# A change to a kernel

A Trainium2 kernel in raw Bass. Each change is traced through the code before it is run; then its result is given, and at the end why.

## The inputs

From the reference program:

~~~python
D_MODEL = 1024
BATCH = 1
SEQ = 256
DEPTH = 2
GRID_W = 64
CTX_LEN = 256
HEAD_DIM = 64
EPS = 1e-6
NEG = -1e30
FOURIER_WIDTH = D_MODEL // 2
FOURIER_GROUPS = 4
FOURIER_GROUP_CH = FOURIER_WIDTH // FOURIER_GROUPS
WIN_Q_HEADS = (D_MODEL // 2) // HEAD_DIM
WIN_KV_HEADS = 2
WIN_RADIUS = 128
WIN_BLOCK = 128
EV_IN_WIDTH = FOURIER_WIDTH + (WIN_Q_HEADS + 2 * WIN_KV_HEADS) * HEAD_DIM
EV_OUT_WIDTH = FOURIER_WIDTH + WIN_Q_HEADS * HEAD_DIM
NA_HEADS = D_MODEL // HEAD_DIM
NA_KH = 8
NA_KW = 16
ROPE_THETA = 10000.0
ROPE_FREQS = HEAD_DIM // 4
D_FF = ((8 * D_MODEL // 3 + 255) // 256) * 256
N_EVEN = (DEPTH + 1) // 2
N_ODD = DEPTH // 2
DEPTH_2 = 1
N_META = 16
D_HY = 512
HY_GROUPS = 8
HY_SHORT = 3
HY_EMB = 33
HY_BANDS = (HY_EMB - 1) // 2
HY_FFN = 64
HY_TARGET = 1e-2
HY_DECAY_HI = 0.3
HY_DECAY_LO = 1.5
D_RG = 1024
RG_HEADS = 8
RG_HEAD_DIM = D_RG // RG_HEADS
RG_CONV = 4
RG_C = 8.0
PEER_HEADS = 8
N_KEYS = 128
N_EXPERTS = N_KEYS * N_KEYS
D_KEY = 256
def setup_inputs(seed=0):
    out = dict(first_inputs(seed))
    for name, value in second_inputs(seed + 1).items():
        if name != "x":
            out[name + "_2"] = value
    return out
def setup_inputs(seed=0):
    import zlib
    import numpy as np
    out = dict(_drawn_inputs(seed))
    spreads = {}
    factors = {'norm1_g': 5.924,
     'norm2_g': 3.662,
     'ev_q_norm': 8.0,
     'ev_k_norm': 8.0,
     'ev_sink': 8.0,
     'od_q_norm': 8.0,
     'od_k_norm': 8.0,
     'od_rel_bias': 8.0,
     'g_final_2': 24.985,
     'b_gate_2': 54.832,
     'hy_freq_2': 37.477,
     'rg_gate_b_2': 200.0,
     'g_ffn_2': 200.0,
     'meta_2': 8.0,
     'g_mix_2': 8.0,
     'hy_conv_b_2': 8.0,
     'hy_w1_2': 2.699,
     'hy_b1_2': 2.699,
     'hy_w2_2': 2.814,
     'hy_b2_2': 3.702,
     'hy_w3_2': 2.704,
     'hy_b3_2': 3.581,
     'rg_conv_b_2': 64.0,
     'rg_gate_w_2': 18.192,
     'rg_lambda_2': 60.672}
    for name, (base, spread) in spreads.items():
        noise = np.random.default_rng([zlib.crc32(name.encode()), seed]).standard_normal(out[name].shape)
        drawn = base * np.exp(spread * noise) if base else spread * noise
        out[name] = __import__('jax').numpy.asarray(drawn.astype(out[name].dtype))
    for name, factor in factors.items():
        out[name] = (out[name] * factor).astype(out[name].dtype)
    return out
~~~

## The kernel

This version passes the check below. Parts that the changes do not touch are left out, as marked.

~~~python
from contextlib import ExitStack
import numpy as np
import concourse.bass as bass
from concourse import mybir
F32 = mybir.dt.float32
F32R = mybir.dt.float32r
U32 = mybir.dt.uint32
ALU = mybir.AluOpType
ACT = mybir.ActivationFunctionType
AX = mybir.AxisListType.X
P = 128
D = 1024
DC = D // P
L = 256
C = 256
T = L + C
QT = L // P
FF = 2816
FC = FF // P
HD = 64
EPS = 1e-6
NEG = -1e30
META = 16
LT = META + L
HY = 512
HC = HY // P
RC = 8
EMB = 33
HF = 64
FQ = 384
TTW = [128, 128, LT - 256]
KEYS = 128
AHEAD = 21
PH = 8
TOPK = 16
RING = 6
# ... lines 37 to 43 stand in the diff
          ("od_in", 24), ("ada1b", 32), ("od_out", 8), ("ffn_gu1", 2 * FC), ("ffn_d1", FC),
          ("w_in2a", 16), ("rg_gate0", 2), ("w_in2b", 12), ("w_in2c", 6), ("rg_gate1", 2), ("w_in2d", 10), ("rg_out", 8),
          ("hy_out", 4), ("w_out2", 8), ("wq", 16), ("peer0", AHEAD), ("peer", 2 * KEYS - AHEAD)]
SLOT = {}
_at = 0
for _n, _c in STREAM:
    SLOT[_n] = _at
    _at += _c
NSLOTS = _at
SPLIT = ("ev_in", "ffn_gu0", "ffn_d0", "od_in", "ffn_gu1", "ffn_d1", "w_in2a", "w_in2b", "w_in2c", "w_in2d", "peer")
ORD = {}
KIND = []
_n = [0, 0]
for _name, _c in STREAM:
    _k = _name in SPLIT
    ORD[_name] = _n[_k]
    for _i in range(_c):
        KIND.append((_k, _n[_k], _name, _i))
        _n[_k] += 1
TILES = [("ev_in", 10), ("ev_out", 8), ("ffn_gu0", 2 * FC), ("ffn_d0", 8), ("od_in", 24), ("od_out", 8),
         ("ffn_gu1", 2 * FC), ("ffn_d1", 8), ("w_in2a", 16), ("rg_gate0", 16), ("w_in2b", 12),
         ("w_in2c", 6), ("rg_gate1", 16), ("w_in2d", 10), ("rg_out", 8), ("hy_out", 8), ("w_out2", 8), ("wq", 16), ("peer0", AHEAD)]
TILE = {}
_at = 0
for _n, _c in TILES:
    TILE[_n] = _at
    _at += _c
PARAMS = [("c", 16), ("ada_b", 96), ("n1g", 16), ("n2g", 16), ("gmix", 8), ("gffn", 8), ("qkg", 4),
          ("sink", 8), ("hcw", 36), ("hcb", 12), ("hskip", 4), ("rcw", 64), ("rcb", 16), ("rgb", 32),
          ("rlam", 16), ("bgate", 16), ("hyb", 4)]
MIX = [(_n, _j) for _n in ("w_in2a", "w_in2b", "w_in2c", "w_in2d") for _j in range(dict(TILES)[_n])]
PAR = {}
_at = 0
for _n, _c in PARAMS:
    PAR[_n] = _at
    _at += _c
NPAR = _at
X0 = 0
H0 = 4096
V10 = 8192
P0 = 12288
SQ0 = 20480
R0 = 26624
SQ10, R10 = 24576, 25600
DFTE0 = 29184
MASKE0 = 30720
BIAS0 = 26624
ATT0 = 34816
COS0 = 40960
SIN0 = 41472
MASKO0 = 41984
SMALL0 = 42496
PR0 = 0
NP0 = 9792
N0 = 11968
RAW0 = 16320
PARTA0, PARTB0, PARTC0 = 30608, 38144, 42496
SQB0 = 14144
XC0, RG0, IG0, TG0, HFW0 = (14144 + 2176 * _i for _i in range(5))
FILT0 = 25024
HID0 = 26448
KF0 = 27536
KS0 = 32768
FCOS0 = 35840
FSIN0 = 36992
ICOS0 = 38144
ISIN0 = 38960
U0 = 14144
VX0 = 17408
UT0 = 18496
UF0 = KS0
YF0 = 0
YT0 = UT0
RGATE0 = 25024
MT0 = 14144
HR0 = 40320
# ... lines 120 to 125 stand in the diff
GF0 = 2048
FS0 = 3072
Q0, S0, S20, TS0, TI0, TIF0 = 0, 6144, 10240, 14336, 14848, 15360
CD0, CD20, CS0, CI0 = 15872, 19968, 24064, 24320
CH0, CL0, CHF0, CLF0, EQ0, EQ20 = 24576, 24832, 25088, 25344, 25600, 27648
E1F0, E2F0, GV0, GM0 = 29696, 29952, 30208, 30464
TAIL0 = 32768
SMALLS = [("ident", 128), ("ones", 128), ("block", 128), ("perm", 128), ("iota", 128), ("iota16", 16),
          ("pick", 12), ("strip", 4)]
SM = {}
_at = 0
for _n, _c in SMALLS:
    SM[_n] = _at
    _at += _c
NSM = _at
PAR0 = SMALL0 + NSM
MOD0 = PAR0 + NPAR
GA0 = MOD0 + 192
CS_0 = GA0 + 64
ST0 = CS_0 + DC * CONDW
RS0 = ST0 + 256
SP0 = RS0 + 512
NSMALL = SP0 + 96 - SMALL0
ATT = [dict(pairs=4, qt=4), dict(pairs=8, qt=2)]
UNITS = 32
PAIRS = UNITS // 2
def ada_strip(k, half):
    return (2 * k + k // 4 % 2) % 4 ^ half
def build(nc, t, out):
    with ExitStack() as ctx:
        small_zone = ctx.enter_context(nc.sbuf_tensor("small_zone", [P, NSMALL], F32))
        ring = ctx.enter_context(nc.sbuf_tensor("weight_ring", [P, RING * 1024], F32))
        with nc.sbuf_tensor("main_zone", [P, TAIL0], F32) as main_zone:
            with nc.sbuf_tensor("tail_zone", [P, SMALL0 - TAIL0], F32) as tail_zone:
                pass
        with nc.sbuf_tensor("residual_place", [P, H0], F32):
            with nc.sbuf_tensor("act_parts", [P, 2 * DC * T], F32R) as act_parts:
                with nc.sbuf_tensor("ffn_hidden_parts", [P, 2 * FC * T], F32R) as ffn_hidden_parts:
                    with nc.sbuf_tensor("first_w_parts", [P, PARTS * 2 * 1024], F32R) as first_w_parts:
                        pass
        with nc.sbuf_tensor("mixer_rows_place", [P, NP0], F32):
# ... lines 167 to 189 left out
        bank = [ctx.enter_context(nc.psum_tensor(f"bank{i}", [P, 512], F32)) for i in range(8)]
        def sem(name):
            return ctx.enter_context(nc.semaphore(name))
        def view(at, *dims, parts=P):
            n = int(np.prod(dims))
            if at >= SMALL0:
                v = small_zone[0:parts, at - SMALL0:at - SMALL0 + n]
            elif at >= TAIL0:
                assert at + n <= SMALL0
                v = tail_zone[0:parts, at - TAIL0:at - TAIL0 + n]
            else:
                assert at + n <= TAIL0
                v = main_zone[0:parts, at:at + n]
            if len(dims) == 2:
                return v.rearrange("p (a b) -> p a b", a=dims[0])
            if len(dims) == 3:
                return v.rearrange("p (a b c) -> p a b c", a=dims[0], b=dims[1])
            if len(dims) == 4:
                return v.rearrange("p (a b c d) -> p a b c d", a=dims[0], b=dims[1], c=dims[2])
            return v
# ... lines 210 to 213 left out
        ident, ones, block64, perm, iota = (small(n) for n in ("ident", "ones", "block", "perm", "iota"))
# ... lines 215 to 270 left out
        act_chain = sem("act_chain")
        dve_chain = sem("dve_chain")
        pool_chain = sem("pool_chain")
        hres_ready = sem("second_residual_ready")
        vx_ready = sem("hyena_product_ready")
        ut_ready = sem("hyena_input_transposed")
        ut_copied = sem("hyena_input_copied")
        hid_ready = sem("filter_hidden_ready")
        hid_arg = sem("filter_argument_ready")
        hid_sin = sem("filter_sine_ready")
        bias_row = sem("filter_bias_row_ready")
        scanned = sem("rg_scanned")
        filt_ready = sem("filter_taps_ready")
        filt_read = sem("filter_taps_read")
        filt_sums = sem("filter_sums_ready")
        dft_ready = sem("dft_ready")
        dft_copied = sem("dft_copied")
        spec_ready = sem("spectrum_ready")
        conv_ready = sem("long_conv_ready")
        hyena_done = sem("hyena_done")
        xc_ready = sem("rg_conv_ready")
        logs_ready = sem("rg_logs_ready")
        decay_ready = sem("rg_decay_ready")
        ratio_ready = sem("rg_ratio_ready")
        mult_ready = sem("rg_mult_ready")
        lam_exp = sem("lambda_exp_ready")
        lam_neg = sem("lambda_neg_ready")
        yr_ready = sem("rg_output_ready")
        merged = sem("merged_ready")
        ks_ready = sem("key_scores_ready")
        ks_copied = sem("key_scores_copied")
        cs_sub = sem("candidate_scores_shifted")
        cs_exp = sem("candidate_scores_exp")
        picks_ready = sem("picks_ready")
        picks_t = sem("picks_transposed")
        picks_copied = sem("picks_copied")
        oh1 = sem("first_one_hot_ready")
        oh2 = sem("second_one_hot_ready")
        keys_staged = sem("first_keys_staged")
        gate_psum = sem("expert_gates_summed")
        gate_copied = sem("expert_gates_copied")
# ... lines 312 to 317 stand in the diff
        parts_begun = sem("expert_blocks_begun")
        w_hi = sem("weight_high_parts")
        w_lo = sem("weight_low_parts")
        a_full = sem("activations_gated")
        a_hi = sem("activation_high_parts")
        eu_ready = sem("expert_products_ready")
        gelu_ready = sem("expert_gelu_ready")
        ea_ready = sem("expert_activations_ready")
        ev_used = sem("expert_activations_used")
        acc_ready = sem("expert_sum_ready")
        ysq_ready = sem("final_squares_ready")
        yvar_ready = sem("final_var_ready")
        ystd_ready = sem("final_std_ready")
        out_ready = sem("out_ready")
        out_done = sem("out_done")
        X = view(X0, DC, T)
        H = view(H0, DC, T)
        HR = view(HR0, DC, LT)
        N2 = view(N20, DC, L)
        raw = view(P0, DC, T)
        gate_act = view(COS0, 2, T)
        TERMS = ((0, 0), (0, 1), (1, 0))
        rstd = view(RS0, T)
        MOD = view(MOD0, 2, 48, 2)
        GA = view(GA0, 2, 2, DC, 2)
        cond = view(CS_0, DC, CONDW)
        ada_cols = [bank[7][:, 0:32], bank[7][:, 0:96], bank[7][:, 0:64]]
        ada_sums = [view(R0 + 1024, 2, 512), view(R0 + 1024, 2, 512), view(SQ10, 2, 512)]
        ADA_BANKS = [(0, 1), (6, 7), (6, 7)]
        PR = view(PR0, 44, LT)
        norms = [
            dict(src=X, n=T, out=H, sq=view(SQ0, DC, T), layer=0, which=0),
            dict(src=X, n=T, out=H, sq=view(SQ0, DC, T), layer=0, which=1),
            dict(src=X, n=T, out=H, sq=view(H0, DC, T), layer=1, which=0),
            dict(src=X[:, :, 0:L], n=L, out=H[:, :, 0:L], sq=view(SQ0, DC, L), layer=1, which=1),
            dict(src=HR, n=LT, out=view(RAW0, DC, LT), sq=view(SQB0, DC, LT), gain="gmix"),
            dict(src=HR[:, :, META:LT], n=L, out=N2, sq=view(SQB0, DC, L), gain="gffn"),
        ]
        BEFORE = {1: "ev_out", 2: "ffn_d0", 3: "od_out", 5: "w_out2"}
        def squared(k, c):
            return sum(DC if j in BEFORE else 1 for j in range(k)) + (c + 1 if k in BEFORE else 1)
# ... lines 359 to 366 left out
        bias = [[view(BIAS0 + (2 * qt + g) * 8 * L, 8, L) for g in range(2)] for qt in range(QT)]
        mask_o = view(MASKO0, QT, L)
        stat = view(ST0, 4, 2 * UNITS)
# ... lines 370 to 386 left out
        def _(sp):
# ... lines 388 to 401 left out
            while s < NSLOTS:
# ... lines 403 to 411 left out
                with sp.Fori(0, run // RING) as i:
                    for j in range(RING):
                        sp.wait_ge(sem_, i * RING + (v + j))
                        src = t["stream"][bass.ds(i * RING + (s + j), 1), :, :].rearrange("a p n -> p (a n)")
                        r = (s + j) % RING
                        sp.dma_start(ring[:, r * 1024:(r + 1) * 1024], src).then_inc(landed[r], 16)
# ... lines 418 to 423 left out
        def _(pe):
            def weights(s, i=None):
                v = 16 * (s // RING + 1)
                pe.wait_ge(landed[s % RING], v if i is None else i * 16 + v)
                return ring[:, (s % RING) * 1024:(s % RING + 1) * 1024].rearrange("p (k m) -> p k m", k=8)
            def bank_of(n, i=None):
                if n >= LB:
                    pe.wait_ge(tile_free, n - LB + 1 if i is None else i * RING + (n - LB + 1))
                return bank[n % LB]
            def project(name, count, rhs, w, start=0, until=None, normed_by=None):
                s0, n0 = SLOT[name], TILE[name]
                def tile(j, i=None):
                    wb = weights(s0 + j, i)
                    o = bank_of(n0 + j, i)
                    for k in range(DC):
                        if j == 0 and normed_by is not None:
# ... lines 440 to 449 left out
                if rounds >= 2:
                    with pe.Fori(0, rounds) as i:
# ... lines 452 to 509 left out
            def project_and_sum(name, rhs, w, k, phase=None):
                for m in range(DC):
                    project(name, DC, rhs, w, m, m + 1)
                    if m == 0 and phase is not None:
# ... lines 514 to 621 left out
            def split_block(n, i=None, parts=None):
                pe.wait_ge(w_lo, n + 1 if i is None else i * RING + (n + 1))
                return (fwp if parts is None else parts)[n % PARTS].rearrange("p h (k m) -> p h k m", k=DC)
# ... lines 625 to 636 left out
            def gate_up(l, w):
                name = f"ffn_gu{l}"
                rounds = 2 * FC // RING
                with pe.Fori(0, rounds) as i:
# ... lines 641 to 713 left out
            def dft(n):
                kind, f = n // 3, n % 3
                src = [ut, ut, ks[:, 0], ks[:, 1]][kind]
# ... lines 717 to 720 left out
                for tt in range(3):
                    mm = pe.matmul(bank[4 + k % 2][:, :], table[0:TTW[tt], tt, f * P:(f + 1) * P],
                                   src[0:TTW[tt], tt, :], start=(tt == 0), stop=(tt == 2))
# ... lines 724 to 800 left out
            packed("hy_out", DC, HC, lambda m, k: yh[:, k, META:LT], L)
            pe.wait_ge(merged, 1)
            project_and_sum("w_out2", MG, L, 5)
            q, kt_ = view(Q0, 16, L), view(KEYT0, 16, KEYS)
            def key_scores(g):
                evacuated(pe, "wq", 4 * g + 4)
                pe.wait_ge(keys_in, 16)
                for tt in range(QT):
                    n = QT * g + tt
                    if n >= 2:
                        pe.wait_ge(ks_copied, n - 1)
                    for j in range(4):
                        mm = pe.matmul(bank[4 + n % 2][:, j * KEYS:(j + 1) * KEYS], q[:, 4 * g + j, tt * P:(tt + 1) * P],
                                       kt_[:, 4 * g + j, :], start=True, stop=True)
                    mm.then_inc(ks_ready, 1)
            for j in range(16):
                project("wq", 16, N2, L, j, j + 1, normed_by=5)
                if j % 4 == 0 and j >= 4:
                    key_scores(j // 4 - 1)
            key_scores(3)
            pe.wait_ge(ks_copied, 8)
            acc = [bank[4 + n] for n in range(4)]
            for n in range(4):
                for j in range(4):
                    c, tt = (n % 2) * 4 + j, n // 2
                    mm = pe.matmul(acc[n][:, j * P:(j + 1) * P], HR[:, c, META + tt * P:META + (tt + 1) * P], ident,
                                   start=(j == 0), stop=False, skip_group_check=True)
            mm.then_inc(seeded, 1)
            project("peer0", AHEAD, N2, L)
            evacuated(pe, "peer0", AHEAD)
            pe.wait_ge(picks_ready, 1)
            for n, at in enumerate((E1F0, E2F0, GV0)):
                for tt in range(QT):
                    mm = pe.transpose(bank[n][:, tt * P:(tt + 1) * P], view(at, QT, P)[:, tt, :], ident)
                mm.then_inc(picks_t, 1)
            pe.wait_ge(picks_copied, 3)
            one1, one2 = view(OH10, 16, P), view(OH20, 16, P)
            def gate_tokens(i=None):
                def at(v, per):
                    return v if i is None else i * per + v
                for g in range(4):
# ... lines 842 to 847 stand in the diff
                    for j in range(4):
                        mm = pe.matmul(bank[g][:, j * P:(j + 1) * P], one1[:, 4 * g + j, :], one2[:, 4 * g + j, :],
                                       start=True, stop=True)
                    mm.then_inc(gate_psum, 1)
            gate_tokens()
            with pe.Fori(1, L // 16) as i:
                gate_tokens(i)
            pe.wait_ge(gate_copied, L // 4)
            pe.wait_ge(n2_split, 1)
            B = ORD["peer"]
            def up(e, b, i=None):
                pe.wait_ge(w_lo, B + b + 1 if i is None else i * RING + (B + b + 1))
                w = wp[(B + b) % PARTS].rearrange("p h (k m) -> p h k m", k=DC)
                for k in range(DC):
                    for n, (hw, hx) in enumerate(TERMS):
                        mm = pe.matmul(bank[e % 3][:, 0:L], w[:, hw, k, :], n2p[:, hx, k, :],
                                       start=(k == 0 and n == 0), stop=(k == DC - 1 and n == 2))
                        if k == 0 and n == 0:
                            mm.then_inc(parts_begun, 1)
                mm.then_inc(eu_ready, 1)
            def spread(e, b, i=None, last=False):
                pe.wait_ge(ea_ready, e + 1 if i is None else i * 3 + (e + 1))
                pe.wait_ge(w_lo, B + b + 1 if i is None else i * RING + (B + b + 1))
                for n in range(4):
                    for m, (ha, hw) in enumerate(TERMS):
                        mm = pe.matmul(acc[n][:, :], ap_[:, e % 3, ha, (n // 2) * P:(n // 2 + 1) * P],
                                       wp[(B + b) % PARTS][:, hw, (n % 2) * 512:(n % 2 + 1) * 512], start=False,
                                       stop=(last and m == 2), skip_group_check=True)
                        if n == 0 and m == 0:
                            mm.then_inc(parts_begun, 1)
                mm.then_inc(acc_ready if last else ev_used, 1)
            for e in range(AHEAD):
                spread(e, e)
            up(AHEAD, AHEAD)
            for e in range(AHEAD, AHEAD + 3):
                up(e + 1, 2 * e + 1 - AHEAD)
                spread(e, 2 * e + 2 - AHEAD)
            with pe.Fori(1, (KEYS - AHEAD) // 3) as i:
                for e in range(AHEAD, AHEAD + 3):
                    up(e + 1, 2 * e + 1 - AHEAD, i)
                    spread(e, 2 * e + 2 - AHEAD, i)
# ... lines 889 to 893 left out
        def _(act):
# ... lines 895 to 899 left out
            def square(k, c):
                evacuated(act, BEFORE[k], c + 1)
                act.activation(norms[k]["sq"][:, c, :], norms[k]["src"][:, c, :], ACT.Square).then_inc(squares_ready, 1)
            def ada_copy(phase):
                act.wait_ge(ada_rows, phase + 1)
                for half in range(2):
                    act.activation(ada_sums[phase][:, half, :], bank[ADA_BANKS[phase][half]][:, :],
                                   ACT.Copy).then_inc(ada_rows_copied, 1)
            def norm(k):
                d = norms[k]
                if k not in BEFORE:
# ... lines 911 to 916 left out
                    act.activation(d["sq"], d["src"], ACT.Square).then_inc(squares_ready, 1)
# ... lines 918 to 928 left out
                for c in range(DC):
                    act.wait_ge(scaled_ready, DC * k + c + 1)
                    if k == 4:
                        act.activation(n0p[:, 0, c, :], d["out"][:, c, :], ACT.Copy).then_inc(fin_hi, 1)
                        continue
                    for a, b, s in halves(d["n"]):
                        shift = MOD[:, d["layer"], 24 * d["which"] + c, s:s + 1]
                        last = act.activation(fin[:, 0, c, a:b], raw[:, c, a:b], ACT.Identity, bias=shift)
# ... lines 937 to 940 left out
            def project_in(l, name, j, first):
# ... lines 942 to 944 left out
                if first <= j < first + QKN[l]:
# ... lines 946 to 948 left out
                    act.activation(view(sq_at, w), b[:, 0:w], ACT.Square).then_inc(qk_squares, 1)
                n = L if l == 1 and j < 8 else T
                act.activation(projections[l][:, j, 0:n], b[:, 0:n], ACT.Copy).then_inc(tile_free, 1)
# ... lines 952 to 958 left out
            def v_copy(l, j):
# ... lines 960 to 963 left out
                act.activation(V[l][:, :, j, :], v_bank(l, j)[:, :].rearrange("p (k n) -> p k n", k=4),
                               ACT.Copy).then_inc(vt_copied, 1)
            def attention(l):
                u0 = l * PAIRS
                us = pairs(l)
                for i in range(PAIRS + 2):
                    if i < PAIRS:
                        n = keys_of(l, us[i][1])
                        for half in range(2):
# ... lines 973 to 975 left out
                            act.activation(e, e, ACT.Exp, bias=stat[:, 1, u:u + 1], accum_out=stat[:, 2, u:u + 1]).then_inc(exp_ready, 1)
                    j = i - 2
                    if 0 <= j < PAIRS:
                        n = keys_of(l, us[j][1]) // P
                        for half in range(2):
# ... lines 981 to 983 left out
                            act.activation(att_pt[:, j % 2, half, 0:n], bank[2 + half][:, 0:n * P].rearrange("p (k n) -> p k n", k=n),
                                           ACT.Copy).then_inc(pt_copied, 1)
            def high(name, b, i=None, parts=None):
                s, n = SLOT[name] + b, ORD[name] + b
                v = 16 * (s // RING + 1)
                act.wait_ge(landed[s % RING], v if i is None else i * 16 + v)
                if n >= PARTS:
                    act.wait_ge(parts_begun, n - PARTS + 2 if i is None else i * RING + (n - PARTS + 2))
                parts = fwp if parts is None else parts
                act.activation(parts[n % PARTS][:, 0, :], ring[:, (s % RING) * 1024:(s % RING + 1) * 1024],
                               ACT.Copy).then_inc(w_hi, 1)
# ... lines 995 to 1033 left out
            for u in range(9):
                if u < 8:
# ... lines 1036 to 1038 left out
                    act.activation(view(SQ0 + 4096 + 512 * (u % 2), 512), bank[4 + u % 2][:, :], ACT.Copy).then_inc(f1_copied, 1)
                if u >= 1:
                    v = u - 1
                    act.wait_ge(f2_ready, v + 1)
                    act.activation(H[:, v // 2, (v % 2) * L:(v % 2 + 1) * L], bank[2 + v % 2][:, 0:L], ACT.Copy).then_inc(f2_copied, 1)
# ... lines 1044 to 1065 left out
            def split2(a, b):
                for j in range(a, b):
                    p = tile(*MIX[j])[:, 0:LT]
                    if j < 8:
                        last = act.activation(PR[:, 12 + j, :], p, ACT.Copy)
                    elif j < 16:
                        last = act.activation(PR[:, 12 + j, :], p, ACT.Gelu_apprx_tanh)
                    elif j < 28:
                        last = act.activation(PR[:, j - 16, :], p, ACT.Copy)
                    else:
                        o = PR[:, j, :] if j < 36 else RGATE[:, j - 36, :]
                        last = act.activation(o, p, ACT.Sigmoid, bias=par("bgate", j - 28))
# ... lines 1078 to 1081 left out
            def gate_tiles(d):
                if d == 1:
                    act.wait_ge(scanned, 1)
                for m in range(16):
                    p = tile(f"rg_gate{d}", m)[:, 0:LT]
                    act.activation([RG, IG][m // 8][:, m % 8, :], p, ACT.Sigmoid,
                                   bias=par("rgb", 16 * d + m)).then_inc(tile_free, 1)
            def decays(d, between):
# ... lines 1090 to 1092 left out
                act.activation(RG, RG, ACT.Exp, scale=-1.0).then_inc(decay_ready, 1)
                act.wait_ge(decay_ready, 2 * d + 1)
                act.activation(XC, RG, ACT.Square).then_inc(decay_ready, 1)
# ... lines 1096 to 1101 left out
            def dft_copy(n):
# ... lines 1103 to 1105 left out
                act.activation([uf, kf][kind // 2][:, kind % 2, f, :], bank[4 + k % 2][:, :], ACT.Copy).then_inc(dft_copied, 1)
# ... lines 1107 to 1129 left out
            for n in range(9, 12):
                dft_copy(n)
            high_mix(40)
            split2(38, 44)
            def ut_copy(tt):
                act.wait_ge(ut_ready, tt + 1)
                act.activation(ut[0:TTW[tt], tt, :], bank[6 + tt % 2][0:TTW[tt], :], ACT.Copy).then_inc(ut_copied, 1)
            for m in range(DC):
                if m == 4:
                    for tt in range(3):
                        ut_copy(tt)
                    for n in range(6):
                        dft_copy(n)
                p = tile("rg_out", m)
                act.activation(MG[:, m, :], p[:, 0:L], ACT.Copy).then_inc(tile_free, 1)
            for c in range(DC):
                square(5, c)
            norm(5)
            q = view(Q0, 16, L)
            act.wait_ge(normed, DC * 6)
            s = view(S0, QT, 4, 512)
            def key_scores(g):
                for tt in range(QT):
                    n = QT * g + tt
                    act.wait_ge(ks_ready, n + 1)
                    act.activation(s[:, tt, g, :], bank[4 + n % 2][:, :], ACT.Copy).then_inc(ks_copied, 1)
            for j in range(16):
                b = tile("wq", j)
                last = act.activation(q[:, j, :], b[:, 0:L], ACT.Copy)
                last.then_inc(tile_free, 1)
                if j % 4 == 0 and j >= 4:
                    key_scores(j // 4 - 1)
            key_scores(3)
            act.activation(n2p[:, 0], N2, ACT.Copy).then_inc(n2_high, 1)
            gates = view(0, KEYS, L)
            for e in range(AHEAD):
                b = tile("peer0", e)
                act.activation(gates[:, e, :], b[:, 0:L], ACT.Gelu_apprx_tanh).then_inc(tile_free, 1)
            act.wait_ge(cs_sub, PH // 2)
            g = view(GV0, QT * PH * TOPK)
            act.activation(g, g, ACT.Exp).then_inc(cs_exp, 1)
# ... lines 1171 to 1182 stand in the diff
                n = e + 1 - AHEAD
                act.wait_ge(eu_ready, n if i is None else i * 3 + n)
                b = bank[e % 3][:, 0:L]
                act.activation(b, b, ACT.Gelu_apprx_tanh).then_inc(gelu_ready, 1)
            for b in range(AHEAD + 1):
                high("peer", b, None, wp)
            for e in range(AHEAD, AHEAD + 3):
                high("peer", 2 * e + 1 - AHEAD, None, wp)
                gelu(e)
                high("peer", 2 * e + 2 - AHEAD, None, wp)
            with act.Fori(1, (KEYS - AHEAD) // 3) as i:
                for e in range(AHEAD, AHEAD + 3):
                    high("peer", 2 * e + 1 - AHEAD, i, wp)
                    gelu(e, i)
                    high("peer", 2 * e + 2 - AHEAD, i, wp)
            for e in range(AHEAD + (KEYS - AHEAD) // 3 * 3, KEYS):
                if e + 1 < KEYS:
                    high("peer", 2 * e + 1 - AHEAD, None, wp)
                gelu(e)
                high("peer", min(2 * e + 2, 2 * KEYS - 1) - AHEAD, None, wp)
            act.wait_ge(acc_ready, 1)
            for n in range(4):
                act.activation(view(FS0, 512), bank[4 + n][:, :], ACT.Square, accum_out=stat[:, 0, n:n + 1]).then_inc(ysq_ready, 1)
                act.wait_ge(ysq_ready, n + 1)
            act.wait_ge(yvar_ready, 1)
            act.activation(stat[:, 1, 0:QT], stat[:, 1, 0:QT], ACT.Sqrt).then_inc(ystd_ready, 1)
        @block.vector
        def _(dve):
            links = [0]
            def link(ins):
                links[0] += 1
                ins.then_inc(dve_chain, 1)
                dve.wait_ge(dve_chain, links[0])
            def ts(o, a, s1, s2, op0, op1=None):
                if op1 is None:
                    return dve.tensor_scalar(o, a, s1, None, op0)
                return dve.tensor_scalar(o, a, s1, s2, op0, op1)
            def stt(o, a, s, b, op0, op1):
                return dve.scalar_tensor_tensor(out=o, in0=a, scalar=s, in1=b, op0=op0, op1=op1)
            def tt_(o, a, b, op):
                return dve.tensor_tensor(o, a, b, op)
            def mods(l, which):
                a, b = [(0, 16), (16, 48)][which]
                phase, at = {(0, 0): (0, 0), (0, 1): (1, 0), (1, 0): (1, 64), (1, 1): (2, 0)}[l, which]
                dve.wait_ge(ada_ready, phase + 1)
                p = ada_cols[phase][:, at:at + 2 * (b - a)].rearrange("p (a b) -> p a b", b=2)
# ... lines 1229 to 1233 left out
            def norm(k):
# ... lines 1235 to 1254 left out
                for c in range(DC):
                    if k >= 4:
                        stt(d["out"][:, c, :], d["src"][:, c, :], par(d["gain"], c), bank[5][:, 0:n],
# ... lines 1258 to 1260 left out
                    else:
                        for a, b, s in halves(n):
                            last = stt(raw[:, c, a:b], d["src"][:, c, a:b], GA[:, d["layer"], d["which"], c, s:s + 1],
# ... lines 1264 to 1304 left out
            def attention(l):
# ... lines 1306 to 1310 left out
                for i in range(PAIRS + 3):
                    if i < PAIRS:
# ... lines 1313 to 1316 left out
                        for half in range(2):
# ... lines 1318 to 1327 left out
                            else:
# ... lines 1329 to 1331 left out
                                last = tt_(s[:, 0:L], b[:, 0:L], bias[qt][pair // 4][:, 2 * (pair % 4) + half, :], ALU.add)
# ... lines 1333 to 1355 left out
            def low(name, b, i=None, parts=None):
                s, n = SLOT[name] + b, ORD[name] + b
                dve.wait_ge(w_hi, n + 1 if i is None else i * RING + (n + 1))
                parts = fwp if parts is None else parts
# ... lines 1360 to 1607 left out
            def top(src, rest, vals, idx, rows):
                for j in rows:
                    last = dve.max(vals(j)[:, 0:8], src(j))
                link(last)
                for j in rows:
                    dve.max_index(idx(j)[:, 0:8], vals(j)[:, 0:8], src(j))
                for j in rows:
                    last = dve.match_replace(rest(j), vals(j)[:, 0:8], src(j), LOWEST)
                link(last)
                for j in rows:
                    last = dve.max(vals(j)[:, 8:16], rest(j))
                link(last)
                for j in rows:
# ... lines 1621 to 1679 left out
            dve.wait_ge(picks_copied, 3)
            dve.wait_ge(seeded, 1)
            one1, one2 = view(OH10, 16, P), view(OH20, 16, P)
            e1, e2, gt = view(E1T0, L), view(E2T0, L), view(GT0, L)
            gates = view(0, KEYS, L)
            def gate_ahead(h, i=None):
                for g in (2 * h, 2 * h + 1):
                    dve.wait_ge(gate_kept, L // 4 - 3 + g if i is None else i * 4 + (g - 3))
                    a = (gates[:, 0:AHEAD, L - 16 + 4 * g:L - 12 + 4 * g] if i is None
                         else gates[:, 0:AHEAD, bass.ds(i * 16 + (4 * g - 16), 4)]).rearrange("p e t -> p t e")
                    tt_(a, bank[g][:, :].rearrange("p (t e) -> p t e", t=4)[:, :, 0:AHEAD], a, ALU.mult).then_inc(gate_copied, 1)
            def rows(i=None):
                def col(v, j, n=1):
                    return v[:, j:j + n] if i is None else v[:, bass.ds(i * 16 + j, n)]
                for g in range(2):
                    if i is not None:
                        dve.wait_ge(gate_psum, i * 4 + (2 * g - 2))
                    tt_(one2[:, 8 * g:8 * g + 8, :], col(e2, 8 * g, 8).unsqueeze(2).broadcast_to([P, 8, P]),
                        iota.unsqueeze(1).broadcast_to([P, 8, P]), ALU.is_equal).then_inc(oh2, 1)
                    for j in range(8 * g, 8 * g + OWN1):
                        ts(one1[:, j, :], iota, col(e1, j), col(gt, j), ALU.is_equal, ALU.mult).then_inc(oh1, 1)
                    if i is not None:
                        gate_ahead(g, i)
            rows()
            with dve.Fori(1, L // 16) as i:
                rows(i)
# ... lines 1706 to 1709 left out
            def gated(e):
                if e >= 3:
                    dve.wait_ge(ev_used, e - 2)
                dve.tensor_copy(ap_[:, e % 3, 0, :], gates[:, e, :]).then_inc(a_hi, 1)
                dve.wait_ge(a_hi, e + 1)
                tt_(ap_[:, e % 3, 1, :], gates[:, e, :], ap_[:, e % 3, 0, :].bitcast(F32), ALU.subtract).then_inc(ea_ready, 1)
            def activate(e, i=None):
                p = bank[e % 3][:, 0:L]
                n = e + 1 - AHEAD
                dve.wait_ge(gelu_ready, n if i is None else i * 3 + n)
                g = gates[:, e, :] if i is None else gates[:, bass.ds(i * 3 + e, 1), :].rearrange("p a t -> p (a t)")
                tt_(p, p, g, ALU.mult).then_inc(a_full, 1)
                dve.wait_ge(a_full, n if i is None else i * 3 + n)
                if i is not None:
# ... lines 1724 to 1727 left out
                dve.wait_ge(a_hi, e + 1 if i is None else i * 3 + (e + 1))
# ... lines 1729 to 1737 left out
            with dve.Fori(1, (KEYS - AHEAD) // 3) as i:
# ... lines 1739 to 1759 left out
        def _(pool):
# ... lines 1761 to 1774 left out
            def attention(l):
                for i, (pair, qt) in enumerate(pairs(l)):
                    for half in range(2):
                        u = 2 * (l * PAIRS + i) + half
                        pool.wait_ge(rsum_ready, u + 1)
                        e = att[:, i % 4, half, 0:keys_of(l, qt)]
                        pool.tensor_scalar(e, e, stat[:, 3, u:u + 1], 1.0, ALU.mult, ALU.mult).then_inc(probs_ready, 1)
            attention(0)
            evacuated(pool, "ffn_d0", DC)
            pool.wait_ge(normed, DC * 3)
            pool.dma_start(view(MASKO0, QT * L), t["mask_odd"][:, :]).then_inc(bias_in, 16)
            for qt in range(QT):
                for qr in range(2):
                    r0 = 3 - (2 * qt + qr)
                    for g in range(2):
                        src = t["rel_bias"][8 * g:8 * g + 8, :, r0 * 64:(r0 + 4) * 64].rearrange("h q k -> q h k")
                        pool.dma_start(bias[qt][g][64 * qr:64 * qr + 64], src).then_inc(bias_in, 16)
            pool.wait_ge(bias_in, 16 * 9)
            for qt in range(QT):
                for g in range(2):
                    last = pool.tensor_tensor(bias[qt][g], bias[qt][g],
                                              mask_o[:, qt, :].unsqueeze(1).broadcast_to([P, 8, L]), ALU.add)
            last.then_inc(bias_masked, 1)
            attention(1)
            evacuated(pool, "ffn_d1", DC)
            pool.dma_start(HR[:, :, 0:META], t["metaT"].rearrange("(c p) n -> p c n", p=P)).then_inc(meta_in, 16)
            pool.wait_ge(x_ready, 1)
            pool.dma_start(view(FCOS0, 3 * FQ), t["dft_cos"][:, :]).then_inc(hyena_in, 16)
            pool.dma_start(view(FSIN0, 3 * FQ), t["dft_sin"][:, :]).then_inc(hyena_in, 16)
            pool.dma_start(view(KF0, 2 * 3 * HY), t["decay"][:, :]).then_inc(hyena_in, 16)
            pool.dma_start(view(FILT0, LT, parts=EMB), t["hyena_z"][:, :]).then_inc(hyena_in, 16)
            pool.dma_start(view(FILT0 + LT, HF, parts=EMB), t["hy_w1"][:, :]).then_inc(hyena_in, 16)
            pool.dma_start(view(FILT0 + LT + HF, HF, parts=HF), t["hy_w2"][:, :]).then_inc(hyena_in, 16)
            pool.dma_start(view(FILT0 + LT + 2 * HF, 2 * HY, parts=HF + 1), t["hy_w3"][:, :]).then_inc(hyena_in, 16)
            pool.wait_ge(tile_ready, TILE["w_in2d"] + 10)
            pool.dma_start(view(ICOS0, 3 * LT), t["idft_cos"][:, :]).then_inc(inverse_in, 16)
            pool.dma_start(view(ISIN0, 3 * LT), t["idft_sin"][:, :]).then_inc(inverse_in, 16)
            pool.wait_ge(hyena_done, 1)
            pool.dma_start(view(KEYT0, 16 * KEYS), t["keysT"][:, :]).then_inc(keys_in, 16)
            pool.wait_ge(n2_high, 1)
            pool.tensor_tensor(n2p[:, 1], N2, n2p[:, 0].bitcast(F32), ALU.subtract).then_inc(n2_split, 1)
# ... lines 1816 to 1846 stand in the diff
def tables():
    f = np.float32
    smalls = np.zeros((P, NSM), f)
    smalls[:, SM["ident"]:SM["ident"] + P] = np.eye(P)
    smalls[:, SM["ones"]:SM["ones"] + P] = 1
    smalls[:, SM["block"]:SM["block"] + P] = np.kron(np.eye(2), np.ones((64, 64)))
    perm = np.zeros((P, P), f)
    for m in range(P):
        if m % 32 < 16:
            perm[m + 16, m] = -1
        else:
            perm[m - 16, m] = 1
    smalls[:, SM["perm"]:SM["perm"] + P] = perm
    smalls[:, SM["iota"]:SM["iota"] + P] = np.arange(P)
    smalls[:, SM["iota16"]:SM["iota16"] + 16] = np.arange(16)
    smalls[::32, SM["strip"]:SM["strip"] + 4] = np.eye(4)
    smalls[:, SM["pick"]:SM["pick"] + 12] = (np.arange(P) % 32)[:, None] == np.arange(12)
    tok = np.arange(L)
    inv = np.power(f(10000.0), -np.arange(16, dtype=f) / f(16)).astype(f)
    ang = np.concatenate([(tok // 64).astype(f)[:, None] * inv, (tok % 64).astype(f)[:, None] * inv], 1)
    cos, sin = np.ones((P, T), f), np.zeros((P, T), f)
    for m in range(P):
        a = ang[:, (m % 64) // 32 * 16 + m % 16].astype(np.float64)
        cos[m, :L], sin[m, :L] = np.cos(a), np.sin(a)
    c = 2 * np.pi * (np.outer(np.arange(P), np.arange(P)) % P) / P
    n = 2 * np.pi * (np.outer(np.arange(L), np.arange(L)) % L) / L
    scale = 1 / np.sqrt(P * L)
    chan = np.concatenate([np.cos(c) * scale, np.sin(c) * scale], 1)
    toks = np.stack([np.cos(n), -np.sin(n)]).reshape(2, 2, P, L).transpose(2, 0, 1, 3).reshape(P, -1)
    dft_even = np.concatenate([chan, toks], 1).astype(f)
    me = np.zeros((L, T), f)
    q, k = np.arange(L)[:, None], np.arange(L)[None]
    me[:, :L] = np.where(np.abs(k - q) <= 128, 0, NEG)
    mask_even = me.reshape(QT, P, T).transpose(1, 0, 2).reshape(P, -1)
    cq = np.arange(64)
    c0 = np.clip(cq - 8, 0, 48)
    ok = (cq[None] >= c0[:, None]) & (cq[None] < c0[:, None] + 16)
    mask_odd = np.tile(np.where(ok, 0, NEG).astype(f), (2, 8))
    nf, N = LT + 1, 2 * LT
    a = 2 * np.pi * (np.outer(np.arange(LT), np.arange(nf)) % N) / N
    def rows(m, n):
# ... lines 1888 to 1901 left out
    return dict(smalls=smalls, rope_cos=cos, rope_sin=sin, dft_even=dft_even, mask_even=mask_even,
                mask_odd=np.ascontiguousarray(mask_odd), dft_cos=rows(np.cos(a), FQ), dft_sin=rows(np.sin(a), FQ),
                idft_cos=rows(((np.cos(a) * wf) / N).T, LT), idft_sin=rows(((np.sin(a) * wf) / N).T, LT),
                decay=np.concatenate([rows(dec, HY), rows(decb, HY)], 1), hyena_z=z.T.astype(f))
# ... lines 1906 to 1912 left out
def layout(x):
# ... lines 1914 to 1930 left out
    gates = packed8(x["rg_gate_w_2"][0].reshape(32, P, P))
    parts["rg_gate0"], parts["rg_gate1"] = gates[:2], gates[2:]
# ... lines 1933 to 1986 left out
~~~

## The check

Each version is built for the chip and then run in the instruction-level simulator with its race detector on. The run must end, and the outputs must be finite and agree with the reference within bounds. A version can fail by a data race, a semaphore race, a deadlock, NaN or inf, wrong values, a read of memory that it has not written, or a refusal by the build. The simulator fills memory that was never written with NaN and refuses most reads of bytes that still belong to an earlier tile.

## Change 1, to the kernel above

~~~diff
--- before.py
+++ after.py
@@ -37,7 +37,8 @@
 PARTS = 3
 LB = 3
 LOWEST = -3.0e38
-OWN1 = 5
+OWN1 = 4
+OWNP = 6
 CONDW = 42
 GROUP = 2
 STREAM = [("ada0a", 16), ("ev_in", 10), ("ada0b", 32), ("ada1a", 16), ("ev_out", 8), ("ffn_gu0", 2 * FC), ("ffn_d0", FC),
@@ -120,6 +121,7 @@
 N20 = 30720
 KEYT0 = 36864
 E1T0, E2T0, GT0 = 38912, 39168, 39424
+NE1T0, NGT0 = 39696, 39952
 OH10 = 36864
 OH20 = 40448
 Y0 = 0
@@ -312,6 +314,9 @@
         fin_hi = sem("input_high_parts")
         seeded = sem("residual_in_sum")
         oh1_pool = sem("first_one_hot_of_gpsimd")
+        oh1_act = sem("first_one_hot_of_scalar")
+        key_distance = sem("key_distance_squared")
+        negated = sem("negated_keys_and_gates")
         n2_high = sem("expert_input_high_parts")
         gate_kept = sem("later_gates_copied")
         n2_split = sem("expert_input_split")
@@ -842,6 +847,7 @@
                     pe.wait_ge(oh1, at(g // 2 * OWN1 + (OWN1 if g % 2 else 4), 2 * OWN1))
                     pe.wait_ge(oh2, at(g // 2 + 1, 2))
                     if g % 2:
+                        pe.wait_ge(oh1_act, at(g // 2 + 1, 2))
                         pe.wait_ge(oh1_pool, at(g // 2 + 1, 2))
                     if i is not None:
                         pe.wait_ge(gate_copied, at(g - 3, 4))
@@ -1171,12 +1177,42 @@
             for n, at in enumerate((E1T0, E2T0, GT0)):
                 act.wait_ge(picks_t, n + 1)
                 act.activation(view(at, L), bank[n][:, 0:L], ACT.Copy).then_inc(picks_copied, 1)
+            for n, at in ((0, NE1T0), (2, NGT0)):
+                act.activation(view(at, L), bank[n][:, 0:L], ACT.Copy, scale=-1.0).then_inc(negated, 1)
             act.wait_ge(n2_split, 1)
-            with act.Fori(0, L // 16) as i:
-                for g in range(4):
-                    act.wait_ge(gate_psum, i * 4 + (g + 1))
-                    act.activation(gates[:, AHEAD:, bass.ds(i * 16 + 4 * g, 4)].rearrange("p e t -> p t e"),
-                                   bank[g][:, :].rearrange("p (t e) -> p t e", t=4)[:, :, AHEAD:], ACT.Copy).then_inc(gate_kept, 1)
+            act.wait_ge(picks_copied, 3)
+            act.wait_ge(negated, 2)
+            act.wait_ge(seeded, 1)
+            one1 = view(OH10, 16, P)
+            gt, ne1, ngt = view(GT0, L), view(NE1T0, L), view(NGT0, L)
+            def first_rows(h, i=None):
+                def col(v, j):
+                    return v[:, j:j + 1] if i is None else v[:, bass.ds(i * 16 + j, 1)]
+                if i is not None:
+                    act.wait_ge(gate_psum, i * 4 + (2 * h - 2))
+                rows = one1[:, 8 * h + OWN1:8 * h + OWNP, :]
+                for m in range(OWNP - OWN1):
+                    last = act.activation(rows[:, m, :], iota, ACT.Square, bias=col(ne1, 8 * h + OWN1 + m))
+                last.then_inc(key_distance, 1)
+                act.wait_ge(key_distance, h + 1 if i is None else i * 2 + (h + 1))
+                for m in range(OWNP - OWN1):
+                    j = 8 * h + OWN1 + m
+                    last = act.activation(rows[:, m, :], rows[:, m, :], ACT.Relu, bias=col(gt, j), scale=col(ngt, j))
+                last.then_inc(oh1_act, 1)
+            def gates_out(h, i=None):
+                for g in (2 * h, 2 * h + 1):
+                    act.wait_ge(gate_psum, L // 4 - 3 + g if i is None else i * 4 + (g - 3))
+                    o = gates[:, AHEAD:, L - 16 + 4 * g:L - 12 + 4 * g] if i is None else gates[:, AHEAD:, bass.ds(i * 16 + (4 * g - 16), 4)]
+                    act.activation(o.rearrange("p e t -> p t e"), bank[g][:, :].rearrange("p (t e) -> p t e", t=4)[:, :, AHEAD:],
+                                   ACT.Copy).then_inc(gate_kept, 1)
+            for h in range(2):
+                first_rows(h)
+            with act.Fori(1, L // 16) as i:
+                for h in range(2):
+                    gates_out(h, i)
+                    first_rows(h, i)
+            for h in range(2):
+                gates_out(h)
             act.wait_ge(gate_copied, L // 4)
             s0 = SLOT["peer"]
             def gelu(e, i=None):
@@ -1816,31 +1852,31 @@
             pool.wait_ge(picks_copied, 3)
             pool.wait_ge(seeded, 1)
             one1 = view(OH10, 16, P)
-            staged = view(ST0, 2, 2, 8 - OWN1)
+            staged = view(ST0, 2, 2, 8 - OWNP)
             def stage(slot, j, i=None):
                 for n, at in enumerate((E1T0, GT0)):
                     v = view(at, L + 16)
-                    last = pool.tensor_copy(staged[:, slot, n], v[:, j:j + 8 - OWN1] if i is None
-                                            else v[:, bass.ds(i * 16 + j, 8 - OWN1)])
+                    last = pool.tensor_copy(staged[:, slot, n], v[:, j:j + 8 - OWNP] if i is None
+                                            else v[:, bass.ds(i * 16 + j, 8 - OWNP)])
                 last.then_inc(keys_staged, 1)
             def first_rows(g):
-                for n in range(8 - OWN1):
-                    last = pool.tensor_scalar(one1[:, 8 * g + OWN1 + n, :], iota, staged[:, g, 0, n:n + 1],
+                for n in range(8 - OWNP):
+                    last = pool.tensor_scalar(one1[:, 8 * g + OWNP + n, :], iota, staged[:, g, 0, n:n + 1],
                                               staged[:, g, 1, n:n + 1], ALU.is_equal, ALU.mult)
                 last.then_inc(oh1_pool, 1)
-            stage(0, OWN1)
+            stage(0, OWNP)
             for g in range(2):
                 pool.wait_ge(keys_staged, g + 1)
                 if g:
                     pool.wait_ge(oh1_pool, g)
-                stage(1 - g, 8 * g + 8 + OWN1)
+                stage(1 - g, 8 * g + 8 + OWNP)
                 first_rows(g)
             with pool.Fori(1, L // 16) as i:
                 for g in range(2):
                     pool.wait_ge(gate_psum, i * 4 + (2 * g - 2))
                     pool.wait_ge(keys_staged, i * 2 + (g + 1))
                     pool.wait_ge(oh1_pool, i * 2 + g)
-                    stage(1 - g, 8 * g + 8 + OWN1, i)
+                    stage(1 - g, 8 * g + 8 + OWNP, i)
                     first_rows(g)
             pool.wait_ge(ea_ready, KEYS)
             pool.dma_start(view(GF0, D), t["g_final"].rearrange("(a n) -> a n", a=1).broadcast_to([P, D])).then_inc(gfinal_in, 16)
~~~

### Trace

1. The diff, hunk by hunk.
- Constants: `OWN1` goes 5 to 4 and `OWNP = 6` is new, so each eight one-hot rows are split between DVE, ACT and Pool.
- Addresses: `NE1T0, NGT0 = 39696, 39952`, each L = 256 floats wide.
- Semaphores: `oh1_act`, `key_distance`, `negated`.
- PE: odd `g` in `gate_tokens` also waits on `oh1_act`; the `oh1` counts shrink through `OWN1`.
- ACT: two negated copies out of banks 0 and 2, new `first_rows`, and a gate copy-out moved into `gates_out` over banks 0 to 3.
- Pool: `staged` and the row ranges use `OWNP`.

2. Row cover. Half h has rows 8h to 8h+7. DVE loops `range(8 * g, 8 * g + OWN1)`: 0-3 and 8-11. ACT takes `8 * h + OWN1:8 * h + OWNP`: 4,5 and 12,13. Pool writes `8 * g + OWNP + n` for n in 0,1: 6,7 and 14,15. Every row has exactly one writer.

3. PE counts. DVE gives 4 `oh1` per half, 8 per trip. The wait is `at(g // 2 * OWN1 + (OWN1 if g % 2 else 4), 2 * OWN1)`: in the first trip 4, 4, 8, 8; at i=1 12, 12, 16, 16; at i=15 124, 124, 128, 128. Group g reads rows 4g to 4g+3, so even groups need DVE rows only, and odd groups need ACT and Pool rows, for which both semaphores are waited at `at(g // 2 + 1, 2)`. The totals are 32 each, and the counts agree.

4. Space of the new buffers. `GT0` is read by Pool as `view(at, L + 16)`, ending at 39696, exactly where `NE1T0` begins. `NGT0` ends at 40208, below `HR0` = 40320 and `OH20` = 40448. An old tenant is the sine table at `ISIN0` 38960 to 39776. Its PE readers are issued before the picks transposes, MATMULs complete in order per the Trainium skill's TensorE page, and ACT writes only after `act.wait_ge(picks_t, n + 1)` has met 3. A later tenant may be `wp`, whose placement is in left-out lines. Its ACT writes come after `act.wait_ge(gate_copied, L // 4)`, which needs `gate_psum` 64, which needs `oh1_act` 32, so the last reads of the negated tables are complete.

5. The negated copies. The lines are `for n, at in ((0, NE1T0), (2, NGT0)):` with `act.activation(view(at, L), bank[n][:, 0:L], ACT.Copy, scale=-1.0).then_inc(negated, 1)`. They read banks 0 and 2 after the three `picks_copied` increments have been issued. Question: who writes those banks next, and is that writer held until these reads end?

PE does `pe.wait_ge(picks_copied, 3)` and enters `gate_tokens()` with i None. At g=0 its waits are `oh1` at 4 and `oh2` at 1. `g % 2` is 0, so neither `oh1_act` nor `oh1_pool` is waited; i is None, so no `gate_copied` either. Then `pe.matmul(bank[g][:, j * P:(j + 1) * P], ...)` writes bank 0, columns 0 to 511, including the 0:256 that ACT is negating.

6. Does something carry the order indirectly? The `oh1` and `oh2` increments come from DVE's `rows()`, whose printed waits are `dve.wait_ge(picks_copied, 3)` and `dve.wait_ge(seeded, 1)`. `picks_copied` reaches 3 when ACT's third plain copy completes. The negated copies are later on ACT's queue, so that count says nothing of their completion. `negated` is waited in a single printed place, `act.wait_ge(negated, 2)`, on ACT itself. So the bank 0 read has no edge to PE's g=0 write.

DVE does an eight-row compare and four row operations first, so in time the negation may well finish ahead; that is timing, not order. The Trainium skill's PSUM page says a TensorE write and a ScalarE access to one bank and quadrant must be kept apart by a semaphore, and that the hardware does not arbitrate.

7. Bank 2 by the same question. PE's g=2 write follows g=1, whose wait is `oh1_act` at 1. That increment follows `act.wait_ge(negated, 2)` on ACT, so both negated reads have ended by then. Bank 2 is ordered, and bank 0 alone is exposed.

8. Arithmetic of the ACT rows. `Square` with bias -e1 gives d² = (k - e1)². `Relu` with scale -gt and bias gt gives relu(gt(1 - d²)): gt at d=0, 0 at |d|=1, and 0 beyond since gt comes from `Exp` and is not negative. The operands are [P,1] columns, which ScalarE takes. The in-place Relu waits `key_distance` at h+1, then i*2+h+1: 1, 2, then 3, 4 at i=1, and 31, 32 at i=15, one increment per call.

9. Overwriting rows 4,5 in trip i. The wait `gate_psum, i * 4 + (2 * h - 2)` is 2 at i=1, h=0, the count after group g=1 of the first trip, which read those rows; for h=1 it is 4; at i=15 it is 58 and 60. On the first pass `OH10` shares `KEYT0`, and its PE readers precede `picks_t` and `seeded`, both waited.

10. Gate copy-out. `gates_out` at i=1 waits 1, 2, 3, 4 and writes tokens 0-15; after the loop it waits 61 to 64 and writes tokens 240-255. DVE's `gate_ahead` waits `gate_kept` at the same numbers, then increments `gate_copied`, which PE awaits at i*4+g-3 before rewriting bank g. No cycle appears: trip 1's g=0 needs `gate_copied` 1, which follows from `gate_psum` 1 alone, and DVE's and ACT's trip 1 rows need only `gate_psum` 2. The `gates` writes over `N2` still follow `act.wait_ge(n2_split, 1)`.

11. Pool. `staged` shrinks to 8 floats. The last `stage` reads columns 262 and 263 of a 272-wide view; for `GT0` these are 39686 and 39687, below `NE1T0` and inside bytes that the sine table filled. The staging semaphores keep their counts.

12. Weighing. One fault stands: ACT's negating read of bank 0 against PE's first gate matmuls into bank 0. It is unordered on every schedule by the printed waits, and PE's `picks_copied` wait precedes the read it would have to cover. Values would probably come out right if timing favours ACT, but a race detector that follows semaphore edges should report the PSUM conflict first. No deadlock, space or legality fault was found beside it.

Verdict before the run: it fails with a data race (chance of passing: 6 in 100).

### Result

The version failed with a data race.

~~~text
PsumBankConflict: PSUM bank conflict (core 0): PE WRITE(bank0) and the earlier Activation READ(bank0) both use PSUM bank 0, partitions 0-31, and nothing orders them: the earlier instruction is Activation instruction #755 and engine PE is only synchronized with Activation instructions through #754.
Prior Instruction I-9340 : ACT Activation out=[dt.float32@tail_zone_set+6928:[[9728, 128], [1, 256]]] in=[dt.float32@bank0_set:[[512, 128], [1, 256]], 0, -1, 0] func=ActivationFunctionType.Copy  update:S[negated_keys_and_gates]++1
Current Instruction I-6830 :  PE Matmult wait:S[second_one_hot_ready]>=1 out=[dt.float32@bank0_set:[[512, 128], [1, 128]]] in=[dt.float32@tail_zone_set+7680:[[9728, 128], [1, 128]], dt.float32@tail_zone_set+4096:[[9728, 128], [1, 128]]] start_tensor_calc=True stop_tensor_calc=True tile_size=(128, 128) tile_position=(0, 0) 
~~~

## Trying a fix

Steps 5 and 6 found this fault. The message's prior side is Activation #755, the bank 0 copy with scale -1 that increments `negated_keys_and_gates`. Its current side is PE's first gate Matmult, whose shown wait is `second_one_hot_ready` at 1. PE knows Activation only through #754.

~~~diff
--- before.py
+++ after.py
@@ -840,4 +840,5 @@
                 mm.then_inc(picks_t, 1)
             pe.wait_ge(picks_copied, 3)
+            pe.wait_ge(negated, 2)
             one1, one2 = view(OH10, 16, P), view(OH20, 16, P)
             def gate_tokens(i=None):
~~~

With `negated` at 2 before `gate_tokens()`, both negating reads have completed when PE writes bank 0, and bank 2 is covered directly too. ACT reaches those copies on `picks_t` alone, which PE has incremented earlier in its own order, so no cycle forms. Counts, addresses and loop waits stay as they were. The remaining risk is a second fault hidden by this early stop, perhaps against left-out lines such as the placement of `wp`. Chance of passing: 88 in 100.

The patched version passed the check.

The run confirms that one PE wait on `negated` removes the reported conflict and that nothing else fails in the simulator; the patched version was not run on a chip. The patch cures the fault. Its count of 2 also holds the group g=0 matmuls behind the bank 2 copy, which they do not need; a count of 1 would cover bank 0, and step 7 covers bank 2. Letting those copies increment `picks_copied` instead, with PE waiting for 5 and ACT's own wait on `negated` replaced by a wait for 5, should serve as well; that form was not run.

## Why change 1 failed

A completion count covers the instructions that increment it and those ordered before them, not a later read on the same queue. The PSUM page of the Trainium skill asks for a semaphore by bank and quadrant. Before the change, the plain copies were ACT's last reads of banks 0 to 2 before the gate matmuls, so `pe.wait_ge(picks_copied, 3)` was enough.

On a chip the page says an overlap is not arbitrated: it raises PSUM_COLLISION and a colliding read mostly returns wrong data. Whether the two would overlap in time was not measured; DVE's one-hot work stands between them.

The trace in hindsight. The verdict was right. Step 5 found the pair and step 6 decided it. Step 7's account of bank 2 holds.

The wait counts listed in steps 3 and 9, and those of `gates_out` and `gate_ahead` in step 10, recount the same. Step 10's argument against a cycle is partly false. `gate_copied` 1 does not follow from `gate_psum` 1 alone, because DVE's `rows(i)` waits for `gate_psum` at 2 before it reaches `gate_ahead(0, i)`; and the second-half rows of trip 1 need `gate_psum` 4, as step 9 says, not only 2. Its conclusion still holds, since all four of those increments come from the first trip, whose groups wait for no `gate_copied`. Step 4's remark on `wp` rests partly on left-out lines, as it says; its remark on the PE readers of the sine table rests on left-out lines too, which it does not say.

The patched version shows that the checker accepts the rest of the change in the simulator, including the placement of the negated tables.

To carry over. When a read of a PSUM bank or another buffer is added after the instruction whose increment frees it for another engine's write, check that the writer waits for the new read or for something ordered after it, as bank 2's writer does through `oh1_act`. A wait on the reader's own engine does not by itself hold the writer.
